# Two-layer model with state-space mixer and product-key expert feed-forward

A Trainium2 kernel in raw Bass, and a series of changes to it. Each change is traced through the code, then its result is given.

Each of two layers streams weight blocks through `w_raw`; the scalar engine copies each block to `w_hi`, the vector engine puts the remainder in `w_lo`, and `project` on the tensor engine sums three products per block into `bank[0]` or `bank[1]`. After the mixer and the output projection, a query loop and a routing loop pick top-k keys, and gate matrices made from them are written to DRAM. The feed-forward then runs over 32 groups of four blocks: `first_product` and `Gelu` give activations, the vector engine multiplies them by gates into `c_hi` and `c_lo`, and `second_product` multiplies these by `v_hi` and `v_lo`, split from `v_raw`. Every engine has its own instruction stream, and counted semaphores such as `s_vh`, `s_vl`, `s_out` and `s_coef` order them. On the vector engine `link` makes an instruction raise `s_dve` and waits for it before the next one.

## The inputs

The reference program's inputs, by name, type and shape:

~~~text
x: float32 [1, 512, 1024]
c: float32 [1, 1024]
ada_w: float32 [2, 1024, 6144]
ada_b: float32 [2, 6144]
mix_norm_g: float32 [2, 1024]
ffn_norm_g: float32 [2, 1024]
w_in: float32 [2, 1024, 2312]
conv_w: float32 [2, 4, 768]
conv_b: float32 [2, 768]
dt_bias: float32 [2, 8]
a_log: float32 [2, 8]
d_skip: float32 [2, 8]
ssd_norm_g: float32 [2, 512]
pool_w: float32 [2, 4, 64, 64]
pool_scale: float32 [2, 256]
w_out: float32 [2, 1024, 1024]
peer_wq: float32 [2, 1024, 2048]
peer_keys: float32 [2, 8, 2, 128, 128]
peer_u: float32 [2, 16384, 1024]
peer_v: float32 [2, 16384, 1024]
final_norm_g: float32 [1024]
~~~

## The kernel

This version passes the check below. Parts that the changes do not touch are left out, as marked.

~~~python
from contextlib import ExitStack, contextmanager
import concourse.bass as bass
from concourse import mybir
F32 = mybir.dt.float32
F32R = mybir.dt.float32r
U32 = mybir.dt.uint32
ALU = mybir.AluOpType
ACT = mybir.ActivationFunctionType
AX = mybir.AxisListType
P = 128
LAYERS = 2
D = 1024
KT = D // P
T = 512
NT = T // P
EPS = 1e-6
HEADS = 8
HD = 64
SB_HEADS = 4
Z0, XS0, B0, C0, XP0, Q0, K0, V0 = 0, 4, 8, 9, 10, 12, 14, 16
N_IN = 18
N_OUT = KT
N_Q = 16
N_KEYS = 128
N_U = N_KEYS
# ... lines 26 to 28 left out
STREAM = U0 + N_U
assert STREAM % 2 == 0 and U0 % 2 == 0 and WQ0 % 2 == 0 and OUT0 % 2 == 0
PAD = 16
PJW = PAD + T
ADA_CHUNK = 512
ADA_CHUNKS = 6 * D // ADA_CHUNK
ADA_TILES = ADA_CHUNK // P
SEGS = 16
PH = 8
TOPK = 16
HK = PH * TOPK
assert HK == P
GROUP = 4
GROUPS = N_KEYS // GROUP
OUTS = GROUPS * KT
GCHUNK = 64
GCHUNKS = T // GCHUNK
QUAD = 4
QUADS = T // QUAD
PARAMS = [("ada_b", 48), ("g_mix", KT), ("g_ffn", KT), ("conv_w", 24), ("conv_b", 6), ("ssd_g", 4),
          ("pool_scale", 2), ("d_skip", 4), ("dt_bias", HEADS), ("a_log", HEADS),
          ("w_dt", KT * HEADS), ("pool_w", 2 * P)]
PCOL = {}
# ... lines 52 to 55 left out
NPAR = _c
DVE_STEPS = 487
ACT_STEPS = 8
class Steps:
    def __init__(self, eng, sem, settled=None):
        self.eng, self.sem, self.settled, self.base, self.n = eng, sem, settled, 0, 0
    def settle(self):
        self.eng.sem_inc(self.settled, 1)
    def link(self, ins):
        ins.then_inc(self.sem, 1)
        self.n += 1
        self.eng.wait_ge(self.sem, self.base + self.n)
    @contextmanager
    def loop(self, i, times, per):
        base, n = self.base, self.n
        self.base, self.n = base + n + i * per, 0
        yield
        assert self.n == per, (self.n, per)
        self.base, self.n = base, n + times * per
def build(nc, xT, cT, final_g, adaw, wst, vst, params, keysT, g_dram, outT):
    vst = vst.rearrange("l g p b d -> l g p (b d)")
    ctx = ExitStack()
    with ctx:
        def sb(name, shape, dt=F32, where=ctx):
            return where.enter_context(nc.sbuf_tensor(name, shape, dt))
        def sem(name):
            return ctx.enter_context(nc.semaphore(name))
# ... lines 83 to 100 left out
        tiny = sb("tiny", [P, 16, 32])
        def pcol(name, n=None):
            a, w = PCOL[name]
            return par[:, a:a + w]
# ... lines 105 to 124 left out
        WA = sum(W4)
# ... lines 126 to 175 left out
        bank = [ctx.enter_context(nc.psum_tensor(f"bank{i}", [P, T], F32)) for i in range(8)]
# ... lines 177 to 190 left out
        s_sq = sem("squares_ready")
        s_ssum = sem("square_sum_done")
        s_var = sem("variance_ready")
        s_root = sem("root_ready")
        s_h32 = sem("normed_ready")
        s_hh = sem("rhs_hi_ready")
        s_rhs = sem("rhs_ready")
        s_dve = sem("dve_steps")
        s_act = sem("act_steps")
        s_dset = sem("dve_waits_settled")
        s_pset = sem("pe_waits_settled")
        s_dtm = sem("dt_done")
        s_dt1 = sem("dt_abs_ready")
        s_dt2 = sem("dt_exp_ready")
        s_dt3 = sem("dt_one_plus_ready")
        s_dt4 = sem("dt_log_ready")
        s_dta = sem("dta_ready")
        s_acs = sem("decay_sums_done")
        s_acv = sem("decay_diffs_ready")
        s_dec = sem("decays_ready")
# ... lines 211 to 267 left out
        def _(sp):
            sp.dma_start(x[:, :, :], xT).then_inc(s_in, 16)
            sp.dma_start(cond[:, :], cT).then_inc(s_in, 16)
            sp.dma_start(fin_g[:, :], final_g).then_inc(s_in, 16)
            def load_w(l, n, s):
                sp.dma_start(w_raw[:, s, :], wst[l, n]).then_inc(s_raw[s], 16)
            def next_w(l, n, s):
                sp.wait_ge(s_wh, l * STREAM + n + 1)
                sp.wait_ge(s_wl, l * STREAM + n + 1)
                load_w(l, n + 2, s)
            def load_gates(l, g, s):
                sp.dma_start(gates[s][:, :, :, :],
                             g_dram[:, :, bass.ds(g * GROUP, GROUP), :].rearrange("c p b t -> p c b t")
                             ).then_inc(s_gin[s], 16)
            def load_v(l, g):
                sp.dma_start(v_raw[:, :, :].rearrange("p b d -> p (b d)"), vst[l, g]).then_inc(s_vin, 16)
            with sp.Fori(0, LAYERS) as l:
                sp.wait_ge(s_gate, l + 1)
                sp.dma_start(par[:, :], params[l]).then_inc(s_par, 16)
                load_w(l, 0, 0)
                load_w(l, 1, 1)
                for c in range(ADA_CHUNKS):
                    if c >= 2:
                        sp.wait_ge(s_adau, l * ADA_CHUNKS + c - 1)
                    sp.dma_start(ada_buf[:, c % 2, :, :], adaw[l, c]).then_inc(s_ada[c % 2], 16)
                with sp.Fori(0, OUT0 // 2) as i:
                    for s in range(2):
                        next_w(l, i * 2 + s, s)
                with sp.Fori(0, N_OUT // 2) as i:
                    for s in range(2):
                        next_w(l, i * 2 + OUT0 + s, s)
                sp.wait_ge(s_rhs, l * 3 + 2)
                sp.dma_start(keys[:, :, :], keysT[l]).then_inc(s_keys, 16)
                with sp.Fori(0, N_Q // 2) as i:
                    for s in range(2):
                        next_w(l, i * 2 + WQ0 + s, s)
                for s in range(2):
                    sp.wait_ge(s_gst[s], (l * (GCHUNKS // 2) + GCHUNKS // 2) * 16)
                load_gates(l, 0, 0)
                load_v(l, 0)
                load_gates(l, 1, 1)
                for j in range(GROUP):
                    next_w(l, U0 + j, j % 2)
                def after(g, s, last=False):
                    for j in range(GROUP):
                        if not (last and j >= 2):
                            next_w(l, g * GROUP + (U0 + GROUP + j), j % 2)
                    sp.wait_ge(s_vh, l * N_U + g * GROUP + GROUP)
                    sp.wait_ge(s_vl, l * N_U + g * GROUP + GROUP)
                    load_v(l, g + 1)
                    if not last:
                        sp.wait_ge(s_coef, l * N_U + g * GROUP + (GROUP + 2))
                        load_gates(l, g + 2, s)
                with sp.Fori(0, GROUPS // 2 - 1) as i:
                    after(i * 2, 0)
                    after(i * 2 + 1, 1)
                after(GROUPS - 2, 0, last=True)
            sp.wait_ge(s_fin, 1)
            sp.dma_start(outT, x[:, :, :]).then_inc(s_ret, 16)
            sp.wait_ge(s_ret, 16)
        @block.gpsimd
        def _(pool):
            pool.memset(ones[:, :], 1.0).then_inc(s_const, 1)
            pool.memset(ident[:, :], 0.0).then_inc(s_const, 1)
            pool.memset(tri_le[:, :], 1.0).then_inc(s_const, 1)
            pool.memset(tri_ge[:, :], 1.0).then_inc(s_const, 1)
            pool.memset(tri_lt[:, :], 1.0).then_inc(s_const, 1)
            pool.iota(iota[:, :], pattern=[[1, P]], base=0, channel_multiplier=0,
                      allow_small_or_imprecise_dtypes=True).then_inc(s_const, 1)
            pool.iota(inv_count[:, :, :], pattern=[[0, 2], [1, T]], base=1, channel_multiplier=0,
                      allow_small_or_imprecise_dtypes=True).then_inc(s_const, 1)
            pool.wait_ge(s_const, 7)
            pool.affine_select(out=ident[:, :], in_=ident[:, :], compare_op=ALU.not_equal, fill=1.0,
                               base=0, pattern=[[-1, P]], channel_multiplier=1).then_inc(s_const, 1)
            pool.affine_select(out=tri_le[:, :], in_=tri_le[:, :], compare_op=ALU.is_ge, fill=0.0,
                               base=0, pattern=[[1, P]], channel_multiplier=-1).then_inc(s_const, 1)
            pool.affine_select(out=tri_ge[:, :], in_=tri_ge[:, :], compare_op=ALU.is_ge, fill=0.0,
                               base=0, pattern=[[-1, P]], channel_multiplier=1).then_inc(s_const, 1)
            pool.affine_select(out=tri_lt[:, :], in_=tri_lt[:, :], compare_op=ALU.is_gt, fill=0.0,
                               base=0, pattern=[[1, P]], channel_multiplier=-1).then_inc(s_const, 1)
        @block.scalar
        def _(act):
            steps = Steps(act, s_act)
            def hi(l, half, s, n=None):
                act.wait_ge(s_raw[s], (l * (STREAM // 2) + half + 1) * 16)
                if n is not None:
                    act.wait_ge(s_tile, l * STREAM + n + 1)
                nc.scalar.activation(w_hi[s][:, :, :].rearrange("p a b -> p (a b)"), w_raw[:, s, :],
                                     ACT.Copy).then_inc(s_wh, 1)
            def norm_squares(gate_sem, gate_val):
                act.wait_ge(gate_sem, gate_val)
                for q in range(2):
                    ins = nc.scalar.activation(h32[:, 4 * q:4 * q + 4, :], x[:, 4 * q:4 * q + 4, :], ACT.Square)
                ins.then_inc(s_sq, 1)
            def root(sem_in, val, src, dst, sem_out):
                act.wait_ge(sem_in, val)
                nc.scalar.activation(dst, src, ACT.Sqrt).then_inc(sem_out, 1)
            def rhs_hi(sem_in, val):
                act.wait_ge(sem_in, val)
                for q in range(2):
                    ins = nc.scalar.activation(hH[:, 4 * q:4 * q + 4, :], h32[:, 4 * q:4 * q + 4, :], ACT.Copy)
                ins.then_inc(s_hh, 1)
            act.wait_ge(s_in, 48)
            nc.scalar.activation(tiny[:, 0, 0:KT], cond[:, :], ACT.Silu).then_inc(s_cond, 1)
            with act.Fori(0, LAYERS) as l:
# ... lines 373 to 383 left out
                with act.Fori(0, N_IN // 2) as i:
                    for s in range(2):
                        hi(l, i + 1, s, i * 2 + s)
                        nc.scalar.activation(pj[:, i * 2 + s, PAD:PJW], bank[s][:, :], ACT.Copy).then_inc(s_taken, 1)
                act.wait_ge(s_acv, l + 1)
                nc.scalar.activation(tiny[:, 9, :], tiny[:, 8, :], ACT.Exp)
# ... lines 390 to 402 left out
                act.wait_ge(s_ygv, l * 4 + 4)
                nc.scalar.activation(y_tok[:, :, :], xbc[:, 0:4, :], ACT.Square).then_inc(s_ysq, 1)
                root(s_yvar, l * 2 + 1, nrm[:, 0, :], nrm[:, 1, :], s_yroot)
                root(s_yvar, l * 2 + 2, nrm[:, 0, :], nrm[:, 1, :], s_yroot)
# ... lines 407 to 420 left out
                with act.Fori(0, N_Q // 2) as i:
                    for s in range(2):
                        hi(l, i + (WQ0 // 2 + 1), s, i * 2 + (WQ0 + s))
                        act.wait_ge(s_sc, l * N_Q + i * 2 + s + 1)
                        nc.scalar.activation(qT[:, s, :], bank[s][:, :], ACT.Copy).then_inc(s_taken, 1)
                with act.Fori(0, NT) as tt:
                    act.wait_ge(s_shift, l * NT + tt + 1)
                    nc.scalar.activation(bestv[:, :, :], bestv[:, :, :], ACT.Exp).then_inc(s_gexp, 1)
                    act.wait_ge(s_rtt, l * NT + tt + 1)
                    nc.scalar.activation(idxT[:, :, bass.ds(tt * P, P)],
                                         bank[2][:, 0:3 * P].rearrange("p (a b) -> p a b", a=3),
                                         ACT.Copy).then_inc(s_idx, 1)
                def store_chunk(c2, s, first):
                    if not first:
                        act.wait_ge(s_gst[s], (l * (GCHUNKS // 2) + c2) * 16)
                    with act.Fori(0, GCHUNK // QUAD // 2) as j:
                        for u in range(2):
                            act.wait_ge(s_gm, l * QUADS + c2 * (2 * GCHUNK // QUAD) + j * 2 + (s * (GCHUNK // QUAD) + u + 3))
                            nc.scalar.activation(
                                stage[s][:, :, bass.ds(j * 2 * QUAD + u * QUAD, QUAD)].rearrange("p e t -> p t e"),
                                bank[2 + u][:, :].rearrange("p (t e) -> p t e", t=QUAD),
                                ACT.Copy).then_inc(s_gv, 1)
                    act.wait_ge(s_gv, l * QUADS + c2 * (2 * GCHUNK // QUAD) + ((s + 1) * (GCHUNK // QUAD)) + 2)
                    act.dma_start(g_dram[c2 * 2 + s].rearrange("p e t -> p (e t)"),
                                  stage[s][:, :, :].rearrange("p e t -> p (e t)")).then_inc(s_gst[s], 16)
                store_chunk(0, 0, True)
                store_chunk(0, 1, True)
                with act.Fori(1, GCHUNKS // 2) as c2:
                    store_chunk(c2, 0, False)
                    store_chunk(c2, 1, False)
                def u_phase(g, s, split_v=True, tail=False):
                    for j in range(GROUP):
                        if not (tail and j >= 2):
                            hi(l, g * (GROUP // 2) + (U0 // 2 + j // 2 + 1), j % 2, g * GROUP + (U0 + j))
                        else:
                            act.wait_ge(s_tile, l * STREAM + g * GROUP + (U0 + j + 1))
                        act.wait_ge(s_coef, l * N_U + g * GROUP + (j + 1))
                        nc.scalar.activation(act_g[:, j % 2, :], bank[j % 2][:, :], ACT.Gelu).then_inc(s_taken, 1)
                        if split_v:
                            if j == 0:
                                act.wait_ge(s_vin, (l * GROUPS + g) * 16)
                                act.wait_ge(s_out, l * OUTS + (g - 1) * KT + 1)
                            nc.scalar.activation(v_hi[:, j, :], v_raw[:, j, :], ACT.Copy).then_inc(s_vh, 1)
                for s in range(2):
                    act.wait_ge(s_gst[s], (l * (GCHUNKS // 2) + GCHUNKS // 2) * 16)
                u_phase(0, 0, split_v=False)
                with act.Fori(0, GROUPS // 2 - 1) as i:
                    u_phase(i * 2 + 1, 1)
                    u_phase(i * 2 + 2, 0)
                u_phase(GROUPS - 1, 1, tail=True)
                act.wait_ge(s_vin, (l * GROUPS + GROUPS) * 16)
                act.wait_ge(s_out, l * OUTS + (GROUPS - 1) * KT + 1)
                for j in range(GROUP):
                    nc.scalar.activation(v_hi[:, j, :], v_raw[:, j, :], ACT.Copy).then_inc(s_vh, 1)
                assert steps.n == ACT_STEPS, steps.n
            norm_squares(s_gate, LAYERS + 1)
            root(s_var, LAYERS * 2 + 1, nrm[:, 0, :], nrm[:, 1, :], s_root)
        @block.tensor
        def _(pe):
            mm = nc.tensor.matmul
            steps = Steps(pe, None, s_pset)
            def project(l, n, s):
                pe.wait_ge(s_wh, l * STREAM + n + 1)
                pe.wait_ge(s_wl, l * STREAM + n + 1)
                pe.wait_ge(s_taken, l * STREAM + n + 1)
                for k in range(KT):
                    for a, b in ((w_hi, hH), (w_hi, hL), (w_lo, hH)):
                        last = mm(bank[s][:, :], a[s][:, k, :], b[:, k, :],
                                  start=(k == 0 and a is w_hi and b is hH),
                                  stop=(k == KT - 1 and a is w_lo))
                last.then_inc(s_tile, 1)
            def norm_sum(val):
                pe.wait_ge(s_sq, val)
                for k in range(KT):
                    last = mm(bank[2][:, :], ones[:, :], h32[:, k, :], start=(k == 0), stop=(k == KT - 1))
                last.then_inc(s_ssum, 1)
# ... lines 497 to 503 left out
            pe.sem_inc(s_add, 4)
            pe.wait_ge(s_const, 11)
            pe.wait_ge(s_cond, 1)
            with pe.Fori(0, LAYERS) as l:
# ... lines 508 to 551 left out
                def decay_rows(tt, g):
                    for h in range(4):
                        last = mm(bank[7 if g == 0 else 2][:, h * P:(h + 1) * P],
                                  dta[:, tt, 4 * g + h:4 * g + h + 1].broadcast_to([P, P]), tri_le[:, :],
                                  start=True, stop=True)
                    last.then_inc(s_r, 1)
# ... lines 558 to 630 left out
                    pe.wait_ge(s_ayv, l * 4 + h + 1)
                pe.wait_ge(s_rhs, l * 3 + 2)
                steps.settle()
                with pe.Fori(0, N_OUT // 2) as i:
                    for s in range(2):
                        project(l, i * 2 + (OUT0 + s), s)
                norm_sum(l * 2 + 2)
                pe.wait_ge(s_rhs, l * 3 + 3)
                pe.wait_ge(s_keys, (l + 1) * 16)
                steps.settle()
                with pe.Fori(0, N_Q // 2) as i:
                    for s in range(2):
                        project(l, i * 2 + (WQ0 + s), s)
                        pe.wait_ge(s_taken, l * STREAM + i * 2 + (WQ0 + s + 3))
                        pe.wait_ge(s_scv, l * N_Q + i * 2 + (s + 1))
                        for tt in range(NT):
                            last = mm(bank[2 + s][:, tt * P:(tt + 1) * P], qT[:, s, tt * P:(tt + 1) * P],
                                      keys[:, bass.ds(i * 2 + s, 1), :].rearrange("p a b -> p (a b)"),
                                      start=True, stop=True)
                        last.then_inc(s_sc, 1)
                pe.wait_ge(s_scv, l * N_Q + N_Q + 2)
                steps.settle()
                with pe.Fori(0, NT) as tt:
                    pe.wait_ge(s_rt, l * NT + tt + 1)
                    for a in range(3):
                        last = nc.tensor.transpose(bank[2][:, a * P:(a + 1) * P], route[:, a, :], ident[:, :])
                    last.then_inc(s_rtt, 1)
                pe.wait_ge(s_idx, l * NT + NT)
                steps.settle()
                with pe.Fori(0, QUADS // 2) as i:
                    for u in range(2):
# ... lines 662 to 667 left out
                def first_product(g):
                    for j in range(GROUP):
                        project(l, g * GROUP + (U0 + j), j % 2)
                def second_product(g, s):
                    pe.wait_ge(s_vh, l * N_U + g * GROUP + GROUP)
                    pe.wait_ge(s_vl, l * N_U + g * GROUP + GROUP)
                    pe.wait_ge(s_coef, l * N_U + g * GROUP + (GROUP + 2))
                    for k in range(KT):
                        pe.wait_ge(s_add, l * OUTS + g * KT + (k + 1))
                        kk = slice(k * P, (k + 1) * P)
                        for b in range(GROUP):
                            for v, c in ((v_hi, c_hi), (v_hi, c_lo), (v_lo, c_hi)):
                                last = mm(bank[2 + k % 4][:, :], v[:, b, kk], c[s][:, b, :],
                                          start=(b == 0 and v is v_hi and c is c_hi),
                                          stop=(b == GROUP - 1 and v is v_lo))
                        last.then_inc(s_out, 1)
                first_product(0)
                with pe.Fori(0, GROUPS // 2 - 1) as i:
                    first_product(i * 2 + 1)
                    second_product(i * 2, 0)
                    first_product(i * 2 + 2)
                    second_product(i * 2 + 1, 1)
                first_product(GROUPS - 1)
                second_product(GROUPS - 2, 0)
                second_product(GROUPS - 1, 1)
            norm_sum(LAYERS * 2 + 1)
        @block.vector
        def _(dve):
            steps = Steps(dve, s_dve, s_dset)
            link = steps.link
            v = nc.vector
            def lo(l, half, s, n=None):
                if n is not None:
                    dve.wait_ge(s_tile, l * STREAM + n + 1)
                dve.wait_ge(s_wh, l * STREAM + half * 2 + (s + 1))
                v.tensor_tensor(w_lo[s][:, :, :].rearrange("p a b -> p (a b)"), w_raw[:, s, :],
                                w_hi[s][:, :, :].rearrange("p a b -> p (a b)").bitcast(F32),
                                ALU.subtract).then_inc(s_wl, 1)
            def inv_root(psum, count, sem_var, sem_root, root_val):
                v.tensor_scalar(nrm[:, 0, :], psum, 1.0 / count, EPS, ALU.mult, ALU.add).then_inc(sem_var, 1)
                dve.wait_ge(sem_root, root_val)
                link(v.reciprocal(nrm[:, 2, :], nrm[:, 1, :]))
                link(v.tensor_tensor(nrm[:, 3, :], nrm[:, 2, :], nrm[:, 2, :], ALU.mult))
                link(v.tensor_tensor(nrm[:, 3, :], nrm[:, 3, :], nrm[:, 0, :], ALU.mult))
                link(v.tensor_scalar(nrm[:, 3, :], nrm[:, 3, :], -0.5, 1.5, ALU.mult, ALU.add))
                link(v.tensor_tensor(nrm[:, 2, :], nrm[:, 2, :], nrm[:, 3, :], ALU.mult))
            def normed(l, which):
                dve.wait_ge(s_ssum, l * 2 + which + 1)
                inv_root(bank[2][:, :], D, s_var, s_root, l * 2 + which + 1)
                link(v.tensor_tensor(h32[:, :, :], x[:, :, :],
                                     nrm[:, 2, :].unsqueeze(1).broadcast_to([P, KT, T]), ALU.mult))
            def modulated(which):
                for k in range(KT):
                    ins = v.tensor_scalar(h32[:, k, :], h32[:, k, :], gs[:, which, k:k + 1],
                                          mod[:, 3 * which, k:k + 1], ALU.mult, ALU.add)
                ins.then_inc(s_h32, 1)
            def rhs_lo(l, which):
                dve.wait_ge(s_hh, l * 3 + which)
                v.tensor_tensor(hL[:, :, :], h32[:, :, :], hH[:, :, :].bitcast(F32),
                                ALU.subtract).then_inc(s_rhs, 1)
            dve.wait_ge(s_const, 11)
            for j, p0, w in ((0, 0, 2), (0, 64, 4), (1, 0, 8), (1, 64, 16)):
                ins = v.tensor_scalar(inv_count[p0:p0 + 64, j, :], inv_count[p0:p0 + 64, j, :], float(w), None, ALU.min)
            ins.then_inc(s_const, 1)
            dve.wait_ge(s_const, 12)
            v.reciprocal(inv_count[:, :, :], inv_count[:, :, :]).then_inc(s_const, 1)
            dve.wait_ge(s_const, 13)
            dve.wait_ge(s_in, 48)
            v.memset(tiny[:, 15, 0:1], 0.0).then_inc(s_gate, 1)
            with dve.Fori(0, LAYERS) as l:
# ... lines 738 to 756 left out
                dve.wait_ge(s_dt2, l + 1)
                v.tensor_scalar(q(5), q(3), 1.0, None, ALU.add).then_inc(s_dt3, 1)
                dve.wait_ge(s_dt4, l + 1)
                link(v.tensor_scalar(q(14), q(5), -1.0, None, ALU.add))
# ... lines 761 to 780 left out
                for j in range(6):
# ... lines 782 to 787 left out
                    v.scalar_tensor_tensor(xbc[:, j, :], src(3), cw[:, j, 3:4], xbc[:, j, :],
                                           ALU.mult, ALU.add).then_inc(s_conv, 1)
                def by_head(n, tt):
                    return tiny[:, n, tt * HEADS:(tt + 1) * HEADS].unsqueeze(2).broadcast_to([P, HEADS, HD])
                def heads(ap):
                    return ap.rearrange("p (h c) -> p h c", c=HD)
                for tt in range(NT):
# ... lines 795 to 806 left out
                for tt in range(NT):
                    for g in range(2):
# ... lines 809 to 812 left out
                        link(v.tensor_tensor(seg[:, g, :].rearrange("p (h c) -> p h c", h=4),
                                             bank[7 if g == 0 else 2][:, :].rearrange("p (h c) -> p h c", h=4),
                                             sums, ALU.subtract))
                        v.tensor_scalar(seg[:, g, :], seg[:, g, :], 0.0, None, ALU.min).then_inc(s_seg, 1)
                    if tt < NT - 1:
                        if tt >= 1:
                            dve.wait_ge(s_y, l * NT + tt)
                        v.tensor_tensor(heads(xdd[:, :]), heads(xdt[:, tt, :]), by_head(11, tt), ALU.mult).then_inc(s_xdd, 1)
                    for g in range(2):
                        dve.wait_ge(s_exp, l * 8 + tt * 2 + g + 1)
# ... lines 823 to 835 left out
                            else:
                                total = tiny[r, 13, tt * HEADS + 4 * g:tt * HEADS + 4 * g + 4].unsqueeze(2).broadcast_to([64, 4, HD])
                                link(v.tensor_tensor(st, st, total, ALU.mult))
                                ins = v.tensor_tensor(st, st, gain, ALU.add)
                            if g == 1:
                                ins.then_inc(s_st, 1)
                    if tt == 0:
                        v.tensor_copy(y_tok[:, tt, :], bank[3][:, :]).then_inc(s_yv, 1)
                    else:
                        for g in range(2):
                            ins = v.tensor_tensor(heads(y_tok[:, tt, g * 256:(g + 1) * 256]), heads(bank[4 + 2 * g][:, 0:256]),
                                                  by_head(9, tt)[:, 4 * g:4 * g + 4, :], ALU.mult)
                        link(ins)
                        v.tensor_tensor(y_tok[:, tt, :], y_tok[:, tt, :], bank[3][:, :], ALU.add).then_inc(s_yv, 1)
                dve.wait_ge(s_zs, l + 1)
                for j in range(4):
                    dve.wait_ge(s_yt, l * 4 + j + 1)
                    link(v.scalar_tensor_tensor(xbc[:, j, :], xbc[:, j, :], pcol("d_skip")[:, j:j + 1],
                                                bank[2 + j][:, :], ALU.mult, ALU.add))
                    v.tensor_tensor(xbc[:, j, :], xbc[:, j, :], pj[:, Z0 + j, PAD:PJW], ALU.mult).then_inc(s_ygv, 1)
                for g in range(2):
                    dve.wait_ge(s_yss, l * 2 + g + 1)
# ... lines 858 to 912 left out
                                               ALU.mult, ALU.add).then_inc(s_taken, 1)
                normed(l, 1)
                modulated(1)
                rhs_lo(l, 3)
                with dve.Fori(0, N_Q // 2) as i:
                    with steps.loop(i, N_Q // 2, 2 * 5):
                        for s in range(2):
                            lo(l, i + (WQ0 // 2 + 1), s, i * 2 + (WQ0 + s))
                            dve.wait_ge(s_sc, l * N_Q + i * 2 + (s + 3))
                            steps.settle()
                            sc = lambda tt: bank[2 + s][:, tt * P:(tt + 1) * P]
                            each = lambda f: [f(tt) for tt in range(NT)][-1]
                            link(each(lambda tt: v.max(v16[:, tt, 0:8], sc(tt))))
                            steps.settle()
                            each(lambda tt: v.max_index(i16[:, tt, 0:8], v16[:, tt, 0:8], sc(tt)))
                            ins = each(lambda tt: v.match_replace(sc2[:, tt, :], v16[:, tt, 0:8], sc(tt), -3.0e38))
                            ins.then_inc(s_scv, 1)
                            dve.wait_ge(s_scv, l * N_Q + i * 2 + (s + 3))
                            steps.settle()
                            link(each(lambda tt: v.max(v16[:, tt, 8:16], sc2[:, tt, :])))
                            steps.settle()
                            link(each(lambda tt: v.max_index(i16[:, tt, 8:16], v16[:, tt, 8:16], sc2[:, tt, :])))
                            link(v.tensor_copy(topv[:, :, bass.ds(i * 2 + s, 1), :].rearrange("p t a k -> p t (a k)"), v16[:, :, :]))
                            link(v.tensor_copy(topi[:, :, bass.ds(i * 2 + s, 1), :].rearrange("p t a k -> p t (a k)"), i16[:, :, :]))
                with dve.Fori(0, NT) as tt:
                    with steps.loop(tt, NT, 16):
                        tv = topv[:, bass.ds(tt, 1), :, :].rearrange("p t (h i) k -> p (t h) i k", i=2)
                        ti = topi[:, bass.ds(tt, 1), :, :].rearrange("p t (h i) k -> p (t h) i k", i=2)
                        full = [P, PH, TOPK, TOPK]
                        link(v.tensor_tensor(cand[:, :, :].rearrange("p h (a b) -> p h a b", a=TOPK),
                                             tv[:, :, 0, :].unsqueeze(3).broadcast_to(full),
                                             tv[:, :, 1, :].unsqueeze(2).broadcast_to(full), ALU.add))
                        steps.settle()
                        each = lambda f: [f(h) for h in range(PH)][-1]
                        link(each(lambda h: v.max(bestv[:, h, 0:8], cand[:, h, :])))
                        steps.settle()
                        each(lambda h: v.max_index(bestp[:, h, 0:8], bestv[:, h, 0:8], cand[:, h, :]))
                        link(each(lambda h: v.match_replace(cand2[:, h, :], bestv[:, h, 0:8], cand[:, h, :], -3.0e38)))
                        steps.settle()
                        link(each(lambda h: v.max(bestv[:, h, 8:16], cand2[:, h, :])))
                        steps.settle()
                        link(each(lambda h: v.max_index(bestp[:, h, 8:16], bestv[:, h, 8:16], cand2[:, h, :])))
                        flat = bestp[:, :, :].rearrange("p h k -> p (h k)")
                        v.tensor_scalar(posu[:, 0, :], flat, 4, None, ALU.logical_shift_right)
                        link(v.tensor_scalar(posu[:, 1, :], flat, 15, None, ALU.bitwise_and))
                        link(v.tensor_copy(gsum[:, 0, :], bestv[:, :, 0]))
                        v.tensor_tensor(bestv[:, :, :], bestv[:, :, :],
                                        gsum[:, 0, :].unsqueeze(2).broadcast_to([P, PH, TOPK]),
                                        ALU.subtract).then_inc(s_shift, 1)
                        link(v.tensor_copy(posf[:, :, :], posu[:, :, :]))
# ... lines 963 to 976 left out
                with dve.Fori(0, QUADS // 2) as i:
                    for u in range(2):
                        dve.wait_ge(s_gm, l * QUADS + i * 2 + (u + 1))
                        for q_ in range(QUAD):
                            t = i * (2 * QUAD) + (u * QUAD + q_)
                            v.tensor_scalar(oneh[:, u, q_, :], iota[:, :], idxT[:, 0, bass.ds(t, 1)], None, ALU.is_equal)
                            ins = v.tensor_scalar(gateh[:, u, q_, :], iota[:, :], idxT[:, 1, bass.ds(t, 1)],
                                                  idxT[:, 2, bass.ds(t, 1)], ALU.is_equal, ALU.mult)
                        ins.then_inc(s_oh, 1)
                def lo_v(g, j):
                    dve.wait_ge(s_vh, l * N_U + g * GROUP + (j + 1))
                    v.tensor_tensor(v_lo[:, j, :], v_raw[:, j, :], v_hi[:, j, :].bitcast(F32),
                                    ALU.subtract).then_inc(s_vl, 1)
                def u_phase(gi, s, split_v=True, tail=False):
                    g = gi * 2 + s
                    for j in range(GROUP):
                        if not (tail and j >= 2):
                            lo(l, g * (GROUP // 2) + (U0 // 2 + j // 2 + 1), j % 2, g * GROUP + (U0 + j))
                        if j == 0:
                            dve.wait_ge(s_gin[s], (l * (GROUPS // 2) + gi + 1) * 16)
                        dve.wait_ge(s_taken, l * STREAM + g * GROUP + (U0 + j + 3))
                        link(v.tensor_tensor(coef[:, j % 2, :].rearrange("p (c t) -> p c t", c=GCHUNKS),
                                             act_g[:, j % 2, :].rearrange("p (c t) -> p c t", c=GCHUNKS),
                                             gates[s][:, :, j, :], ALU.mult))
                        link(v.tensor_copy(c_hi[s][:, j, :], coef[:, j % 2, :]))
                        v.tensor_tensor(c_lo[s][:, j, :], coef[:, j % 2, :], c_hi[s][:, j, :].bitcast(F32),
                                        ALU.subtract).then_inc(s_coef, 1)
                        if split_v:
                            lo_v(g - 1, j)
                def v_phase(g):
                    for k in range(KT):
                        dve.wait_ge(s_out, l * OUTS + g * KT + (k + 2))
                        v.scalar_tensor_tensor(x[:, k, :], bank[2 + k % 4][:, :], mod[:, 5, k:k + 1], x[:, k, :],
                                               ALU.mult, ALU.add).then_inc(s_add, 1)
                U_STEPS = 2 * GROUP
                u_phase(0, 0, split_v=False)
                with dve.Fori(0, GROUPS // 2 - 1) as i:
                    with steps.loop(i, GROUPS // 2 - 1, 2 * U_STEPS):
                        u_phase(i, 1)
                        v_phase(i * 2)
                        u_phase(i + 1, 0)
                        v_phase(i * 2 + 1)
                u_phase(GROUPS // 2 - 1, 1, tail=True)
                v_phase(GROUPS - 2)
                for j in range(GROUP):
                    lo_v(GROUPS - 1, j)
                v_phase(GROUPS - 1)
                dve.wait_ge(s_add, l * OUTS + (OUTS + 4))
                v.memset(tiny[:, 15, 0:1], 0.0).then_inc(s_gate, 1)
                assert steps.n == DVE_STEPS, steps.n
# ... lines 1027 to 1031 left out
def kernel(**inputs):
# ... lines 1033 to 1036 left out
    L = LAYERS
    def cols(v, n=KT):
        return v.reshape(L, n, P).transpose(0, 2, 1)
    def tiles(w):
        return w.reshape(L, KT, P, -1, P).transpose(0, 3, 2, 1, 4)
# ... lines 1042 to 1071 left out
    aps = [nc.dram_tensor(k, v.shape, F32, kind="ExternalInput").ap() for k, v in arrays.items()]
    g_dram = nc.dram_tensor("gate_matrices", (GCHUNKS, P, N_KEYS, GCHUNK), F32).ap()
    out = nc.dram_tensor("outT", (P, KT, T), F32, kind="ExternalOutput").ap()
# ... lines 1075 to 1079 left out
~~~

## The check

Each version is built for the chip and then run in the instruction-level simulator with its race detector on. The run must end, and the outputs must be finite and agree with the reference within bounds. A version can fail by a data race (a PSUM bank conflict among them), a semaphore race, a deadlock, NaN or inf, wrong values, a read of memory that it has not written, or a refusal by the build. The simulator fills memory that was never written with NaN and refuses most reads of bytes that still belong to an earlier tile.

## Change 1, to the kernel above

~~~diff
--- before.py
+++ after.py
@@ -39,6 +39,7 @@
 HK = PH * TOPK
 assert HK == P
 GROUP = 4
+V_SPLIT = ((0, 1), (2,), (3,), ())
 GROUPS = N_KEYS // GROUP
 OUTS = GROUPS * KT
 GCHUNK = 64
@@ -450,17 +451,18 @@
                     store_chunk(c2, 1, False)
                 def u_phase(g, s, split_v=True, tail=False):
                     for j in range(GROUP):
+                        if split_v:
+                            if j == 0:
+                                act.wait_ge(s_vin, (l * GROUPS + g) * 16)
+                                act.wait_ge(s_out, l * OUTS + (g - 1) * KT + 1)
+                            for b in V_SPLIT[j]:
+                                nc.scalar.activation(v_hi[:, b, :], v_raw[:, b, :], ACT.Copy).then_inc(s_vh, 1)
                         if not (tail and j >= 2):
                             hi(l, g * (GROUP // 2) + (U0 // 2 + j // 2 + 1), j % 2, g * GROUP + (U0 + j))
                         else:
                             act.wait_ge(s_tile, l * STREAM + g * GROUP + (U0 + j + 1))
                         act.wait_ge(s_coef, l * N_U + g * GROUP + (j + 1))
                         nc.scalar.activation(act_g[:, j % 2, :], bank[j % 2][:, :], ACT.Gelu).then_inc(s_taken, 1)
-                        if split_v:
-                            if j == 0:
-                                act.wait_ge(s_vin, (l * GROUPS + g) * 16)
-                                act.wait_ge(s_out, l * OUTS + (g - 1) * KT + 1)
-                            nc.scalar.activation(v_hi[:, j, :], v_raw[:, j, :], ACT.Copy).then_inc(s_vh, 1)
                 for s in range(2):
                     act.wait_ge(s_gst[s], (l * (GCHUNKS // 2) + GCHUNKS // 2) * 16)
                 u_phase(0, 0, split_v=False)
@@ -990,6 +992,9 @@
                 def u_phase(gi, s, split_v=True, tail=False):
                     g = gi * 2 + s
                     for j in range(GROUP):
+                        if split_v:
+                            for b in V_SPLIT[j]:
+                                lo_v(g - 1, b)
                         if not (tail and j >= 2):
                             lo(l, g * (GROUP // 2) + (U0 // 2 + j // 2 + 1), j % 2, g * GROUP + (U0 + j))
                         if j == 0:
@@ -1001,8 +1006,6 @@
                         link(v.tensor_copy(c_hi[s][:, j, :], coef[:, j % 2, :]))
                         v.tensor_tensor(c_lo[s][:, j, :], coef[:, j % 2, :], c_hi[s][:, j, :].bitcast(F32),
                                         ALU.subtract).then_inc(s_coef, 1)
-                        if split_v:
-                            lo_v(g - 1, j)
                 def v_phase(g):
                     for k in range(KT):
                         dve.wait_ge(s_out, l * OUTS + g * KT + (k + 2))
~~~

The change moves the `v_hi` and `v_lo` splits to the head of each `j` step of both `u_phase` functions, spread by `V_SPLIT`. Two things are to be checked: whether the `s_vin` and `s_out` waits, now ahead of `hi` and the `Gelu`, can always be met, and whether each `lo_v` overwrites `v_lo` only after `second_product` has finished reading the previous group.

The scalar head of group g waits for `(l * GROUPS + g) * 16`, the load of g - 1, and for `l * OUTS + (g - 1) * KT + 1`. `v_phase` awaits product k with `(k + 2)`, so `s_out` runs one ahead and this value stands for the last product of g - 2. Sync issues that load in `after(g - 2)`, for g = 1 ahead of the loop; the last two of its `next_w` calls need blocks split at j = 0 and 1 of phase g - 1, the first two blocks split earlier, and its `s_vh` and `s_vl` counts come from that phase. `second_product` of g - 2 precedes `first_product` of g and uses splits from phase g - 1, while `v_phase` of g - 2 precedes phase g on the vector engine. Neither wait needs a `hi` or `Gelu` of phase g, so both are met.

`lo_v` for g - 1 overwrites `v_lo` that `second_product` of g - 2 read. Ahead of phase g in the vector queue, `v_phase` of g - 2 waits at k = 7 for `(g - 2) * 8 + 9`, all eight products. `V_SPLIT` names blocks 0 to 3 once each, so `s_vl` still rises by four per group and the reads are finished first.

Verdict: it passes the check.

Result: the version passed the check.

## Change 2, on top of change 1

~~~diff
--- before.py
+++ after.py
@@ -313,9 +313,10 @@
                     for j in range(GROUP):
                         if not (last and j >= 2):
                             next_w(l, g * GROUP + (U0 + GROUP + j), j % 2)
-                    sp.wait_ge(s_vh, l * N_U + g * GROUP + GROUP)
-                    sp.wait_ge(s_vl, l * N_U + g * GROUP + GROUP)
-                    load_v(l, g + 1)
+                        if j == 2:
+                            sp.wait_ge(s_vh, l * N_U + g * GROUP + GROUP)
+                            sp.wait_ge(s_vl, l * N_U + g * GROUP + GROUP)
+                            load_v(l, g + 1)
                     if not last:
                         sp.wait_ge(s_coef, l * N_U + g * GROUP + (GROUP + 2))
                         load_gates(l, g + 2, s)
~~~

The change moves `load_v` and its `s_vh` and `s_vl` waits in `after` from behind the four weight loads to just behind the third. Two things are to be checked: whether `s_vh` and `s_vl` can reach their values without the weight block that `next_w` requests at `j == 3`, and whether every read of `v_raw` for group `g` is finished when `load_v` refills it.

`s_vh` gets its four increments for group g in `u_phase` of g + 1: blocks 0 and 1 at j = 0, block 2 at j = 1, block 3 at the head of j = 2. Ahead of that last copy `hi` has run for j = 0 and 1, on weight blocks U0 + 4(g + 1) + 2 and + 3, which `next_w` requests at j = 0 and 1 of `after(g)`. The `lo_v` calls stand at the same heads, behind `lo` for the same two blocks. The request at j == 3 is for block U0 + 4(g + 1) + 5, which `hi` reads at j = 3, behind all four splits. Both counts are therefore reached without it.

`v_raw` for group g is read by four `v_hi` copies and four `lo_v` subtractions, and each raises `s_vh` or `s_vl` when it completes. Each semaphore rises by `GROUP` per group, and the waits ask for `l * N_U + g * GROUP + GROUP`. The Trainium skill's page "DMA: Bandwidth & Descriptors" says that the issuing sequencer waits before dispatch, so the refill starts after all eight reads.

Verdict: it passes the check.

Result: the version passed the check.

## Change 3, to the kernel above

~~~diff
--- before.py
+++ after.py
@@ -923,14 +923,11 @@
                             sc = lambda tt: bank[2 + s][:, tt * P:(tt + 1) * P]
                             each = lambda f: [f(tt) for tt in range(NT)][-1]
                             link(each(lambda tt: v.max(v16[:, tt, 0:8], sc(tt))))
-                            steps.settle()
                             each(lambda tt: v.max_index(i16[:, tt, 0:8], v16[:, tt, 0:8], sc(tt)))
                             ins = each(lambda tt: v.match_replace(sc2[:, tt, :], v16[:, tt, 0:8], sc(tt), -3.0e38))
                             ins.then_inc(s_scv, 1)
                             dve.wait_ge(s_scv, l * N_Q + i * 2 + (s + 3))
-                            steps.settle()
                             link(each(lambda tt: v.max(v16[:, tt, 8:16], sc2[:, tt, :])))
-                            steps.settle()
                             link(each(lambda tt: v.max_index(i16[:, tt, 8:16], v16[:, tt, 8:16], sc2[:, tt, :])))
                             link(v.tensor_copy(topv[:, :, bass.ds(i * 2 + s, 1), :].rearrange("p t a k -> p t (a k)"), v16[:, :, :]))
                             link(v.tensor_copy(topi[:, :, bass.ds(i * 2 + s, 1), :].rearrange("p t a k -> p t (a k)"), i16[:, :, :]))
@@ -942,15 +939,11 @@
                         link(v.tensor_tensor(cand[:, :, :].rearrange("p h (a b) -> p h a b", a=TOPK),
                                              tv[:, :, 0, :].unsqueeze(3).broadcast_to(full),
                                              tv[:, :, 1, :].unsqueeze(2).broadcast_to(full), ALU.add))
-                        steps.settle()
                         each = lambda f: [f(h) for h in range(PH)][-1]
                         link(each(lambda h: v.max(bestv[:, h, 0:8], cand[:, h, :])))
-                        steps.settle()
                         each(lambda h: v.max_index(bestp[:, h, 0:8], bestv[:, h, 0:8], cand[:, h, :]))
                         link(each(lambda h: v.match_replace(cand2[:, h, :], bestv[:, h, 0:8], cand[:, h, :], -3.0e38)))
-                        steps.settle()
                         link(each(lambda h: v.max(bestv[:, h, 8:16], cand2[:, h, :])))
-                        steps.settle()
                         link(each(lambda h: v.max_index(bestp[:, h, 8:16], bestv[:, h, 8:16], cand2[:, h, :])))
                         flat = bestp[:, :, :].rearrange("p h k -> p (h k)")
                         v.tensor_scalar(posu[:, 0, :], flat, 4, None, ALU.logical_shift_right)
~~~

The change removes the `settle` calls between the top-k instructions in the query loop and the routing loop, keeping the one after the `s_sc` wait. Two things are to be checked: whether the `link` waits alone order the `v.max` writes of `v16` and `bestv` before `max_index` and `match_replace`, and whether `sc2` and `cand2` are complete when the second `v.max` reads them.

In the query loop four `v.max` write `v16[:, tt, 0:8]`, and `each` hands the fourth to `link`, which has it raise `s_dve` and then runs `self.eng.wait_ge(self.sem, self.base + self.n)`. The Trainium skill's page "VectorE: DVE Perf Modes" states that a semaphore, or one Vector instruction in between, removes a stale read on that engine. All four slices have both. The routing loop does the same with eight `v.max` into `bestv`. The removed `settle` is `self.eng.sem_inc(self.settled, 1)`: it raises a count that no printed line waits for, holds nothing back and leaves `self.n` alone. `max_index` and `match_replace` therefore find finished maxima.

`sc2` is written by four `match_replace`, the fourth raising `s_scv`. `pe.wait_ge(s_scv, l * N_Q + N_Q + 2)` asks for 18 after 16 tiles, so the count starts two ahead, and `i * 2 + (s + 3)` is this tile's own increment. That wait remains before the second `v.max`. `cand2` is written by eight `match_replace` whose last sits inside `link`. Both buffers are complete when read.

Verdict: it passes the check.

Result: the version passed the check.

## Change 4, to the kernel above

~~~diff
--- before.py
+++ after.py
@@ -637,7 +637,6 @@
                 norm_sum(l * 2 + 2)
                 pe.wait_ge(s_rhs, l * 3 + 3)
                 pe.wait_ge(s_keys, (l + 1) * 16)
-                steps.settle()
                 with pe.Fori(0, N_Q // 2) as i:
                     for s in range(2):
                         project(l, i * 2 + (WQ0 + s), s)
@@ -649,7 +648,6 @@
                                       start=True, stop=True)
                         last.then_inc(s_sc, 1)
                 pe.wait_ge(s_scv, l * N_Q + N_Q + 2)
-                steps.settle()
                 with pe.Fori(0, NT) as tt:
                     pe.wait_ge(s_rt, l * NT + tt + 1)
                     for a in range(3):
~~~

The change removes two `settle` calls on the tensor engine, one ahead of the query loop and one ahead of the `route` transposes. Two things are to be checked: whether the `s_rhs` and `s_keys` waits alone order the matmuls in the loop after the writes of `hL` and `keys`, and whether the `s_scv` wait alone keeps the transposes off `bank[2]` until its scores are read.

`rhs_lo(l, 3)` writes `hL` and raises `s_rhs` on that subtraction, itself behind `s_hh` at `l * 3 + 3`, so the count `l * 3 + 3` covers `hH` and `hL`. `keys` is loaded by one DMA per layer that adds 16 to `s_keys`, so `(l + 1) * 16` is this layer's full completion. Both waits stay in the tensor queue ahead of the loop, and `hL` and `keys` are moving operands, read by the matmuls behind those waits. `settle` is `self.eng.sem_inc(self.settled, 1)`, an increment that holds nothing and that no printed line waits for, so the order is intact.

`bank[2]` holds the scores of even tiles, the last being tile 14. They are read by `v.max`, `max_index` and `match_replace`, and the last `match_replace` raises `s_scv`. The vector engine awaits its own increment for tile i * 2 + s as `i * 2 + (s + 3)`, so tile 15 at i = 7, s = 1 gives 18, the `N_Q + 2` that the tensor engine waits for. Between tile 14's reads and that increment stand four linked instructions of tile 14 in the vector's FIFO queue, so the transposes find `bank[2]` read.

Verdict: it passes the check.

Result: the version passed the check.
